# A change to a kernel

A Trainium2 kernel in raw Bass. Each change is traced through the code before it is run; then its result is given, and at the end why.

## The inputs

From the reference program:

~~~python
D_MODEL = 1024
BATCH = 1
SEQ = 512
DEPTH = 1
DEC_BATCH = 8
DEC_SEQ = 1
PAST_LEN = 2048
PAGE_SIZE = 128
MLA_HEADS = 8
D_NOPE = 128
D_ROPE = 64
D_QK = D_NOPE + D_ROPE
D_V = 128
D_LATENT = 512
ROPE_THETA = 10000.0
Q_BLOCK = 128
D_INNER = 2 * D_MODEL
SSM_HEADDIM = 64
SSM_HEADS = D_INNER // SSM_HEADDIM
SSM_GROUPS = 4
D_STATE = 128
CONV_W = 4
CONV_DIM = D_INNER + 2 * SSM_GROUPS * D_STATE
SSD_CHUNK = 128
PEER_HEADS = 8
N_KEYS = 128
N_EXPERTS = N_KEYS * N_KEYS
D_KEY = 256
PEER_TOPK = 16
TOK_BLOCK = 128
N_ADA = 6
EPS = 1e-6
IN_SPLITS = (MLA_HEADS * D_QK, D_LATENT, D_ROPE, D_INNER, CONV_DIM, SSM_HEADS, D_MODEL, D_MODEL)
IN_DIM = sum(IN_SPLITS)
IN_OFFSETS = tuple(int(v) for v in np.cumsum(IN_SPLITS)[:-1])
kernel_name = "hybrid_mla_ssd_peer_adaln_step"
~~~

The reference program's inputs, by name, type and shape:

~~~text
x_prompt: float32 [1, 512, 1024]
x_sample: float32 [8, 1, 1024]
c_prompt: float32 [1, 1024]
c_sample: float32 [8, 1024]
cache_ckv: float32 [1, 160, 128, 512]
cache_kpe: float32 [1, 160, 128, 64]
page_table: int32 [8, 16]
state_conv: float32 [1, 8, 3, 3072]
state_ssm: float32 [1, 8, 32, 64, 128]
w_ada: float32 [1, 1024, 6144]
b_ada: float32 [1, 6144]
g_mix: float32 [1, 1024]
w_in: float32 [1, 1024, 9312]
g_q: float32 [1, 192]
g_ckv: float32 [1, 512]
w_uk: float32 [1, 512, 8, 128]
w_uv: float32 [1, 512, 8, 128]
g_k: float32 [1, 192]
conv_w: float32 [1, 4, 3072]
conv_b: float32 [1, 3072]
dt_bias: float32 [1, 32]
a_log: float32 [1, 32]
d_skip: float32 [1, 32]
g_ssm: float32 [1, 2048]
w_br_a: float32 [1, 1024, 1024]
w_br_b: float32 [1, 2048, 1024]
w_out: float32 [1, 1024, 1024]
g_ffn: float32 [1, 1024]
peer_wq: float32 [1, 1024, 2048]
peer_keys1: float32 [1, 8, 128, 128]
peer_keys2: float32 [1, 8, 128, 128]
peer_u: float32 [1, 16384, 1024]
peer_v: float32 [1, 16384, 1024]
~~~

## The kernel

This version passes the check below. Parts that the changes do not touch are left out, as marked.

~~~python
from contextlib import ExitStack, contextmanager
import numpy as np
import concourse.bass as bass
from concourse import mybir
F32 = mybir.dt.float32
I32 = mybir.dt.int32
F32R = mybir.dt.float32r
U32 = mybir.dt.uint32
ALU = mybir.AluOpType
ACT = mybir.ActivationFunctionType
X = mybir.AxisListType.X
P = 128
D = 1024
KD = D // P
TP = 512
TS = 8
T = TP + TS
TT = TP // P
H = 8
NOPE, ROPE, DV, LAT = 128, 64, 128, 512
# ... lines 21 to 23 left out
NT = PAST // PAGE
DI, HD, SH, G, N = 2048, 64, 32, 4, 128
KI = DI // P
CD = DI + 2 * G * N
KC = CD // P
CW = 4
PH, NK, DK, TK = 8, 128, 256, 16
# ... lines 31 to 33 left out
HALF = T // 2
NEG = -1e30
C_Q, C_CKV, C_KPE, C_Z, C_XBC, C_DT, C_GA, C_GB = 0, 12, 16, 17, 33, 57, 58, 66
class Chain:
    def __init__(self, eng, sem):
        self.eng, self.sem, self.n = eng, sem, 0
# ... lines 40 to 43 left out
class Mem:
    def __init__(self, nc, ctx, tag):
        self.nc, self.ctx, self.tag = nc, ctx, tag
    def sb(self, name, shape, dt=F32):
        return self.ctx.enter_context(self.nc.sbuf_tensor(f"{self.tag}_{name}", shape, dt))
    def ps(self, name, shape, dt=F32):
        return self.ctx.enter_context(self.nc.psum_tensor(f"{self.tag}_{name}", shape, dt))
    def sem(self, name):
        return self.nc.alloc_semaphore(f"{self.tag}_{name}")
@contextmanager
def own_semaphores(nc):
    before = nc.snapshot_sems()
# ... lines 56 to 60 left out
def constants(nc, K):
    with ExitStack() as ctx:
        m = Mem(nc, ctx, "cst")
        filled, made = m.sem("filled"), m.sem("made")
        block = ctx.enter_context(nc.Block())
        @block.gpsimd
        def _(pool):
            for tile, value in ((K["ident"], 0.0), (K["ones"], 1.0), (K["bias"], 0.0), (K["keep"], 1.0),
                                (K["last"], 0.0), (K["eps"], EPS)):
                pool.memset(tile[:], value).then_inc(filled, 1)
            pool.wait_ge(filled, 6)
            pool.affine_select(out=K["ident"][:, :], in_=K["ident"][:, :], compare_op=ALU.not_equal, fill=1.0,
                               base=0, pattern=[[-1, P]], channel_multiplier=1).then_inc(made, 1)
            pool.affine_select(out=K["bias"][:, :], in_=K["bias"][:, :], compare_op=ALU.is_ge, fill=NEG,
                               base=0, pattern=[[-1, P]], channel_multiplier=1).then_inc(made, 1)
            pool.affine_select(out=K["keep"][:, :], in_=K["keep"][:, :], compare_op=ALU.is_ge, fill=0.0,
                               base=0, pattern=[[1, P]], channel_multiplier=-1).then_inc(made, 1)
            pool.affine_select(out=K["last"][:, :], in_=K["last"][:, :], compare_op=ALU.not_equal, fill=1.0,
                               base=-TS, pattern=[[0, P]], channel_multiplier=1).then_inc(made, 1)
            pool.wait_ge(made, 4)
# ... lines 81 to 99 stand in the diff
        if j >= self.banks:
            pe.wait_ge(self.copied, j + 1 - self.banks)
        for k in range(KD):
            q = k % 4
            last = pe.matmul(ps[WIDE * q:WIDE * q + WIDE, :], self.cT[:, k, :], self.w[:, b, k, :], start=(k < 4), stop=(k >= 4), skip_group_check=True)
        last.then_inc(self.multiplied, 1)
    def copy(self, act, j, ps):
        act.wait_ge(self.multiplied, j + 1)
        if j >= 2:
            act.wait_ge(self.summed, j - 1)
        act.activation(self.quarters[:, j % 2, :], ps, ACT.Copy).then_inc(self.copied, 1)
    def total(self, pe, j, ps):
        pe.wait_ge(self.copied, j + 1)
        if j >= self.banks:
            pe.wait_ge(self.added, j + 1 - self.banks)
        pe.matmul(ps[0:TS + 1, :], self.K["sum4"][:, :], self.quarters[:, j % 2, :], start=True, stop=True).then_inc(self.summed, 1)
    def add(self, dve, j, ps, out):
        dve.wait_ge(self.summed, j + 1)
        dve.wait_ge(self.bias_in[j % 2], 16 * (j // 2 + 1))
        dve.tensor_tensor(out, ps[0:TS + 1, :], self.bias[:, j % 2, :], ALU.add).then_inc(self.added, 1)
def conditioned(nc, A, K, S, h_hi, h_lo, ahead, W):
    with ExitStack() as ctx:
        m = Mem(nc, ctx, "ada")
        c_rows, rows = m.sb("c_rows", [TS + 1, D]), m.sb("rows", [TS + 1, 4, ADA_GROUP])
        NX = -(-(TT + 1) * D // T)
        x = S["x"][:, 0:NX, :].rearrange("p k t -> p (k t)")[:, 0:(TT + 1) * D].rearrange("p (t d) -> p t d", d=D)
        xT = S["x"][:, NX:NX + KD, :]
        squares, gain = m.sb("squares", [P, D]), m.sb("gain", [P, KD])
        ss, ms, rms, rstd = (m.sb(n, [P, TT + 1]) for n in ("ss", "ms", "rms", "rstd"))
        mul, add = m.sb("mul", [P, KD, TS + 1]), m.sb("add", [P, KD, TS + 1])
        psT, psM = m.ps("psT", [P, 2 * KD, TS + 1]), m.ps("psM", [P, KD, TS + 1])
        turned_row = lambda j, i: (psM if j % 2 == 0 else psT[:, KD:2 * KD, :])[:, 4 * (j // 2) + i, :]
        psA, psB, psX = m.ps("psA", [P, 2, 512]), m.ps("psB", [P, 2, 512]), m.ps("psX", [P, 2, 4, P])
        c_in, x_in, gain_in, ahead_in = m.sem("c_in"), m.sem("x_in"), m.sem("gain_in"), m.sem("ahead_in")
        turned, cT_ready, zeroed, made = m.sem("turned"), m.sem("cT_ready"), m.sem("zeroed"), m.sem("made")
        summed, meaned, rooted, inverted, normed = m.sem("summed"), m.sem("meaned"), m.sem("rooted"), m.sem("inverted"), m.sem("normed")
        x_turned, x_copied, rows_turned, moded, chain = m.sem("x_turned"), m.sem("x_copied"), m.sem("rows_turned"), m.sem("moded"), m.sem("chain")
# ... lines 137 to 143 stand in the diff
            sp.dma_start(c_rows[0:TS, :], A["c_sample"]).then_inc(c_in, 16)
            sp.dma_start(c_rows[TS:TS + 1, :], A["c_prompt"]).then_inc(c_in, 16)
            ada.load(sp, 0)
            sp.dma_start(x[:, 0:TT, :], A["x_prompt"].rearrange("b (t p) d -> p (b t) d", p=P)).then_inc(x_in, 16)
            sp.dma_start(x[0:TS, TT, :], A["x_sample"].rearrange("b t d -> (b t) d")).then_inc(x_in, 16)
            ada.load(sp, 1)
            sp.dma_start(gain[:, :], A["g_mix"].rearrange("l (k p) -> p (l k)", p=P), allow_slow_non_contiguous=True).then_inc(gain_in, 16)
            ada.load(sp, 2)
            ada.load(sp, 3)
            W.load(sp, 0, 1)
            for to, of in ahead:
                sp.dma_start(to, of).then_inc(ahead_in, 16)
            sp.wait_ge(ahead_in, 16 * len(ahead))
        @block.gpsimd
        def _(pool):
            pool.memset(K["cT"][:, :, :], 0.0).then_inc(zeroed, 1)
            W.round(pool, 0)
        @block.tensor
        def _(pe):
            def rows_part(j):
                ada.multiply(pe, j, psA[:, j % 2, :])
                ada.total(pe, j, psB[:, j % 2, :])
                pe.wait_ge(ada.added, j + 1)
# ... lines 167 to 191 left out
        def _(act):
# ... lines 193 to 203 left out
            for t, n in enumerate(tiles):
                act.activation(x[0:n, t, :], x[0:n, t, :], ACT.Copy, scale=rstd[0:n, t:t + 1]).then_inc(normed, 1)
            ada.copy(act, 2, psA[:, 0, :])
            def rounded_rows(first, end):
                for k in range(first, end):
                    act.wait_ge(h_made, k + 1)
                    act.activation(h_hi[:, k, :], xT[:, k, :], ACT.Copy).then_inc(rounded, 1)
# ... lines 211 to 214 left out
        def _(dve):
# ... lines 216 to 218 left out
            def scale_of(c):
# ... lines 220 to 222 left out
                dve.scalar_tensor_tensor(mul[:, at, :], psM[:, at, :], 1.0, gain[:, at].unsqueeze(2).to_broadcast([P, 4, TS + 1]), ALU.add, ALU.mult).then_inc(moded, 1)
# ... lines 224 to 226 left out
            def moved(c):
# ... lines 228 to 231 left out
                dve.tensor_tensor(xT[:, at, TP:T], xT[:, at, TP:T], add[:, at, 0:TS], ALU.add).then_inc(samples_made, 1)
# ... lines 233 to 245 left out
            dve.tensor_scalar(ms[:, 0:TT], ss[:, 0:TT], 1.0 / D, EPS, ALU.mult, ALU.add).then_inc(meaned, 1)
            dve.tensor_scalar(ms[0:TS, TT:NT_], ss[0:TS, TT:NT_], 1.0 / D, EPS, ALU.mult, ALU.add).then_inc(meaned, 1)
# ... lines 248 to 253 left out
            for t, n in enumerate(tiles):
# ... lines 255 to 262 left out
            W.lower(dve, 0)
# ... lines 264 to 267 left out
def lower(dve, hi, lo, x, hi_made, lo_made, value):
    dve.wait_ge(hi_made, value)
    dve.tensor_tensor(lo, x, hi.bitcast(F32), ALU.subtract).then_inc(lo_made, 1)
def products(pe, out, w_parts, x_parts, first, last):
    (w_hi, w_lo), (x_hi, x_lo) = w_parts, x_parts
    pe.matmul(out, w_hi, x_hi, start=first, stop=False)
# ... lines 274 to 305 stand in the diff
        for k in range(KD):
            for s in range(2):
                cols = slice(s * HALF, (s + 1) * HALF)
                last = products(pe, out[:, s, 0:HALF], (self.hi[:, c % 4, k, :], self.lo[:, c % 4, k, :]),
                                (h_hi[:, k, cols], h_lo[:, k, cols]), k == 0, k == KD - 1)
        last.then_inc(self.multiplied, 1)
def chunks_from(first, n):
    return [first + P * j for j in range(n)]
SCALE = float(DQK) ** -0.5
class Steps:
    def __init__(self, eng, sem, n, turn):
        self.eng, self.sem, self.size, self.base, self.n = eng, sem, n, turn * n, 0
# ... lines 318 to 326 left out
class AttentionInputs:
    def __init__(self, n, shared):
        self.v_space = n.sb("v", [P, 2 * KL * T])
        spaced = lambda at: self.v_space[:, at:at + KL * T].rearrange("p (k t) -> p k t", k=KL)
# ... lines 331 to 345 left out
    def load_latents(self, sp, A, proj):
        half = ROPE // 2
        sp.dma_start(self.raw, proj[C_CKV:C_CKV + KL].rearrange("c p t -> p c t")).then_inc(self.ckv_in, 16)
        sp.dma_start(self.g_ckv[:, :], A["g_ckv"].rearrange("l (k p) -> p (l k)", p=P), allow_slow_non_contiguous=True).then_inc(self.ckv_in, 16)
        sp.dma_start(self.w_uk, A["w_uk"].rearrange("l (k p) h d -> p (l k) (h d)", p=P)).then_inc(self.w_uk_in, 16)
        sp.dma_start(self.kpeT[:, :], proj[C_KPE, 0:ROPE, :]).then_inc(self.rope_in, 16)
        sp.dma_start(self.kpe_sw[0:half, :], proj[C_KPE, half:ROPE, :]).then_inc(self.rope_in, 16)
        sp.dma_start(self.kpe_sw[half:ROPE, :], proj[C_KPE, 0:half, :]).then_inc(self.rope_in, 16)
        for at in (0, ROPE):
# ... lines 355 to 367 left out
    def load_samples(self, sp, A, proj):
        half = ROPE // 2
        heads = proj.rearrange("c p t -> (c p) t")[0:H * DQK].rearrange("(h r) t -> r h t", h=H)
        sp.dma_start(self.qs_r[:], heads[NOPE:DQK, :, TP:T]).then_inc(self.qs_in, 16)
        sp.dma_start(self.qs_sw[0:half], heads[NOPE + half:DQK, :, TP:T]).then_inc(self.qs_in, 16)
        sp.dma_start(self.qs_sw[half:ROPE], heads[NOPE:NOPE + half, :, TP:T]).then_inc(self.qs_in, 16)
# ... lines 374 to 378 left out
def attention(nc, A, K, L, I, oT, spare, outs, yT, g_ssm):
    with ExitStack() as ctx:
# ... lines 381 to 393 left out
        top, shift, total, share = (m.sb(n, [P, TT]) for n in ("top", "shift", "total", "share"))
# ... lines 395 to 414 left out
        scored, shifted, exped, shared, p_turned, p_copied, weighed, kept = (m.sem(n) for n in (
            "scored", "shifted", "exped", "shared", "p_turned", "p_copied", "weighed", "kept"))
        stored, kpe_stored, chain = [m.sem(f"stored{b}") for b in range(2)], m.sem("kpe_stored"), m.sem("chain")
        block = ctx.enter_context(nc.Block())
        ident, ones = K["ident"], K["ones"]
        halves = lambda ap: ap.rearrange("p (s t) -> p s t", s=2)
        @block.sync
        def _(sp):
            sp.wait_ge(kpe_copied, 2)
            sp.dma_start(outs["kpe_p"][0, 0].rearrange("(t p) d -> p t d", p=P), kpe_tok[:, 0:TT, :]).then_inc(kpe_stored, 16)
            sp.dma_start(outs["kpe_s"][0, :, 0, :], kpe_tok[0:TS, TT, :]).then_inc(kpe_stored, 16)
            for t in range(TT):
                sp.wait_ge(c_copied, t + 1)
                sp.dma_start(outs["ckv_p"][0, 0, t * P:(t + 1) * P, :], by_token[:, t % 2, :]).then_inc(stored[t % 2], 16)
            sp.wait_ge(c_copied, NTL)
            sp.dma_start(outs["ckv_s"][0, :, 0, :], L["ckv_new"][:, :]).then_inc(kpe_stored, 16)
            sp.wait_ge(kpe_stored, 48)
            sp.wait_ge(stored[0], 32)
            sp.wait_ge(stored[1], 32)
        @block.gpsimd
        def _(pool):
            pool.memset(select[:, :, :], 0.0).then_inc(zeroed, 1)
            pool.memset(qs[:, :, :], 0.0).then_inc(zeroed, 1)
            pool.memset(mask[:, :, :], 0.0).then_inc(zeroed, 1)
            pool.wait_ge(zeroed, 3)
            pool.memset(select[:, 0, 0:1], 1.0).then_inc(made, 1)
            pool.memset(select[:, 1, 1:2], 1.0).then_inc(made, 1)
            pool.wait_ge(made, 2)
            pool.memset(select[0:ROPE, 2, 0:1], 1.0).then_inc(made, 1)
            pool.wait_ge(made, 3)
            pool.memset(select[ROPE:P, 2, 1:2], 1.0).then_inc(made, 1)
            pool.wait_ge(made, 4)
            pool.affine_select(out=mask[:, :, :], in_=mask[:, :, :], compare_op=ALU.is_equal, fill=NEG, base=0,
                               pattern=[[-1, TS], [0, H]], channel_multiplier=1).then_inc(made, 1)
# ... lines 449 to 697 left out
        def _(dve):
            then = Chain(dve, chain)
            wide = lambda ap, k: ap.unsqueeze(2).to_broadcast([ap.shape[0], ap.shape[1], k])
# ... lines 701 to 731 left out
                    then(dve.tensor_tensor(bank[q][:, w - P:w], bank[q][:, w - P:w], K["bias"][:, :], ALU.add))
# ... lines 733 to 808 left out
LAST = CW - 1 + TS
# ... lines 810 to 813 left out
def convolution(nc, A, K, S, W, FIRST, h_hi, h_lo, proj, outs, held):
    with ExitStack() as ctx:
# ... lines 816 to 820 left out
        rows_out = m.sb("rows_out", [LAST, 2, 512])
# ... lines 822 to 825 left out
        rows_stored = [m.sem(f"rows_stored{b}") for b in range(2)]
        rows_turned, rows_copied, stored = m.sem("rows_turned"), m.sem("rows_copied"), m.sem("stored")
        block = ctx.enter_context(nc.Block())
# ... lines 829 to 831 left out
        def _(sp):
            W.load(sp, 1, LAST_C + 2)
            sp.dma_start(outs["conv_s"][0, :, 0:CW - 2, :], A["state_conv"][0, :, 1:CW - 1, :]).then_inc(stored, 16)
            sp.wait_ge(drained, KC + 2)
            sp.dma_start(proj[C_KPE, 0:ROPE, :], y[ROPE:P, 0, :]).then_inc(stored, 16)
            sp.wait_ge(stored, 32)
        @block.gpsimd
        def _(pool):
            pool.memset(raw[:, :, 0:CW - 1], 0.0).then_inc(padded, 1)
            for c in range(1, LAST_C):
                W.round(pool, c)
            pool.memset(K["spread"][:, :], 1.0).then_inc(spread, 1)
            pool.wait_ge(spread, 1)
            pool.affine_select(out=K["spread"][:, :], in_=K["spread"][:, :], compare_op=ALU.is_ge, fill=0.0,
                               base=0, pattern=[[1, DI]], channel_multiplier=-HD).then_inc(spread, 1)
            pool.wait_ge(spread, 2)
            pool.affine_select(out=K["spread"][:, :], in_=K["spread"][:, :], compare_op=ALU.is_ge, fill=0.0,
                               base=HD - 1, pattern=[[-1, DI]], channel_multiplier=HD)
            W.round(pool, LAST_C)
            W.round(pool, LAST_C + 1)
# ... lines 852 to 868 left out
        def _(act):
# ... lines 870 to 872 left out
            for c in range(KC + 1):
                if c < KC:
# ... lines 875 to 882 left out
                    act.activation(y[:, s, 0:TP], raw[:, s, 0:TP], ACT.Identity, scale=params[:, c, NR:NR + 1],
                                   bias=params[:, c, b0:b0 + 1])
                    act.activation(y[:, s, TP:], params[:, c, 0:NR:CW - 1], ACT.Identity, scale=params[:, c, NR:NR + 1],
                                   bias=params[:, c, b0:b0 + 1]).then_inc(began, 1)
# ... lines 887 to 889 left out
                if c and c % 4 == 0:
                    g = c // 4 - 1
                    cols = slice(g * 512, (g + 1) * 512)
# ... lines 893 to 931 left out
def prompt_scan(nc, A, K, S, W, FIRST, h_hi, h_lo, proj, acs_dram, outs, shared):
# ... lines 933 to 935 left out
    with ExitStack() as ctx:
# ... lines 937 to 946 left out
        to_end, end = m.sb("to_end", [P, SH]), m.sb("end", [P, SH])
# ... lines 948 to 955 left out
        block = ctx.enter_context(nc.Block())
# ... lines 957 to 974 left out
        def _(sp):
            for q in range(4):
                sp.dma_start(heads_of(ce, q), acs_all[:, q * HP:(q + 1) * HP, 0:P].to_broadcast([P, HP, P])).then_inc(read_in[q], 16)
            W.load(sp, FIRST + 2, FIRST + GATES)
            for q in range(4):
                sp.wait_ge(out_copied, q + 1)
                sp.dma_start(outs["ssm_p"][0, 0].rearrange("(k a) p n -> (a p) k n", a=2)[:, 4 * q:4 * q + 4, :],
                             state_out[:, q % 2, :].rearrange("p (k n) -> p k n", k=4)).then_inc(stored[q % 2], 16)
            sp.wait_ge(stored[0], 32)
            sp.wait_ge(stored[1], 32)
        @block.gpsimd
        def _(pool):
            for n in range(2, GATES):
                W.round(pool, FIRST + n)
# ... lines 989 to 1073 left out
        def _(dve):
# ... lines 1075 to 1080 left out
            for c in range(TT):
# ... lines 1082 to 1121 left out
                view = lambda ap: ap.rearrange("p (h d) -> p h d", d=HD)
# ... lines 1123 to 1135 left out
def sample_scan(nc, A, K, S, W, FIRST, h_hi, h_lo, proj, acs_dram, outs):
    ORDER = 9
    with ExitStack() as ctx:
# ... lines 1139 to 1145 left out
        bias, a_log = m.sb("bias", [SH, 1]), m.sb("a_log", [SH, 1])
# ... lines 1147 to 1151 left out
        NR_ = 2 * TS + 1
        rates_in, rates, dtx = m.sb("rates_in", [SH, NR_]), m.sb("rates", [P, KI, NR_]), m.sb("dtx", [P, KI, TS])
        y = m.sb("y", [P, KI, TS])
        psS, psB = m.ps("psS", [P, KI, NR_]), m.ps("psB", [P, 2, 512])
        wide = m.sb("wide", [P, 2 * G, P])
# ... lines 1157 to 1163 left out
        block = ctx.enter_context(nc.Block())
# ... lines 1165 to 1169 left out
        def _(sp):
            sp.dma_start(bias[:, :], A["dt_bias"].rearrange("l h -> h l")).then_inc(loaded, 16)
            sp.dma_start(a_log[:, :], A["a_log"].rearrange("l h -> h l")).then_inc(loaded, 16)
            sp.dma_start(rates_in[:, 2 * TS:], A["d_skip"].rearrange("l h -> h l")).then_inc(loaded, 16)
            W.load(sp, FIRST + 2, LAST_C + 2)
        @block.scalar
        def _(act):
# ... lines 1177 to 1182 left out
            for c, chunk in enumerate(CHUNKS):
# ... lines 1184 to 1188 left out
                act.dma_start(proj[chunk], out[:, c % 2]).then_inc(out_stored[c % 2], 16)
# ... lines 1190 to 1244 left out
        def _(dve):
# ... lines 1246 to 1252 left out
            dve.tensor_scalar(x[:, :], S["dt_raw"][:, :], bias[:, :], None, ALU.add).then_inc(biased, 1)
# ... lines 1254 to 1283 left out
            for b in range(TS):
                at = {seq: c for c, seq in sequence_at.items()}[b]
                dve.tensor_copy(wide[:, :, :], S["x"][:, XB:XB + 2 * G, TP + b:TP + b + 1].to_broadcast([P, 2 * G, P])).then_inc(widened, 1)
# ... lines 1287 to 1290 left out
                for g in range(G):
                    ks = slice(4 * g, 4 * g + 4)
# ... lines 1293 to 1298 left out
                for g in range(G):
                    ks = slice(4 * g, 4 * g + 4)
# ... lines 1301 to 1308 left out
def gated_norm(nc, A, K, S, proj, I):
    with ExitStack() as ctx:
# ... lines 1311 to 1317 left out
        gated, squared, added, rooted, chain = (m.sem(n) for n in ("gated", "squared", "added", "rooted", "chain"))
        gain_in = m.sem("gain_in")
        block = ctx.enter_context(nc.Block())
        @block.sync
        def _(sp):
            sp.dma_start(S["g_ssm"][:, :], A["g_ssm"].rearrange("l (k p) -> p (l k)", p=P), allow_slow_non_contiguous=True).then_inc(gain_in, 16)
            for k in range(KI):
                if k >= NB:
                    sp.wait_ge(gated, k - NB + 1)
                sp.dma_start(z[:, k % NB, :], proj[C_Z + k]).then_inc(z_in[k % NB], 16)
            I.load_queries(sp, A, proj)
        @block.gpsimd
        def _(pool):
            I.load_latents(pool, A, proj)
            I.load_samples(pool, A, proj)
        @block.scalar
        def _(act):
            for k in range(KI):
                act.wait_ge(gated, k + 1)
                if k >= NS:
                    act.wait_ge(added, k - NS + 1)
                act.activation(sq[:, k % NS, :], S["x"][:, k, :], ACT.Square).then_inc(squared, 1)
            act.wait_ge(added, KI)
            act.activation(rstd, ps[:, :, 0:HALF], ACT.Sqrt, scale=1.0 / DI, bias=K["eps"][:, :]).then_inc(rooted, 1)
        @block.tensor
        def _(pe):
            for k in range(KI):
                pe.wait_ge(squared, k + 1)
                for s in range(2):
                    last = pe.matmul(ps[:, s, 0:HALF], K["ones"][:, :], sq[:, k % NS, s * HALF:(s + 1) * HALF],
                                     start=(k == 0), stop=(k == KI - 1))
                last.then_inc(added, 1)
        @block.vector
        def _(dve):
            then = Chain(dve, chain)
            for k in range(KI):
                dve.wait_ge(z_in[k % NB], 16 * (k // NB + 1))
                dve.tensor_tensor(S["x"][:, k, :], S["x"][:, k, :], z[:, k % NB, :], ALU.mult).then_inc(gated, 1)
            dve.wait_ge(rooted, 1)
            then(dve.reciprocal(rstd, rstd))
# ... lines 1358 to 1440 stand in the diff
                dve.wait_ge(gated, d + 1)
# ... lines 1442 to 1450 stand in the diff
PAGE_LAG = 5
FIRST_PAGE, PAGE_SPAN = 62, 376
PAGE_AHEAD = 14
PE_EVERY = 8
UNITS, PARTS = TT * PH, 16
NSLOT, EXTRA = TT * SL, TK // 2
PAGES = TS * NT
QW = H
WX = QW + H * NOPE + QW
# ... lines 1460 to 1462 left out
def search_buffers(m):
    pairs = m.sb("pairs", [P, 2, TK, TK])
    return {"s2": m.sb("s2", [P, 2, NK]), "v": m.sb("v16", [P, 2, TK]), "at": m.sb("at", [P, 2, TK], U32),
# ... lines 1466 to 1468 left out
            "exps": m.sb("exps", [P, TK]), "total": m.sb("total", [P, 1]),
            "count_i": m.sb("count_i", [P, TK], I32), "count": m.sb("count", [P, TK])}
def search_part(dve, find, found, shifted, exped, chosen, i, p, s, ids, gate):
    s2, v, at, at_f, cand, cand2, best, j, part, part_f, hot, picked, exps, total, count = (find[k] for k in (
        "s2", "v", "at", "at_f", "cand", "cand2", "best", "j", "part", "part_f", "hot", "picked", "exps", "total", "count"))
    flat = lambda tile: tile[:, :, :].rearrange("p a b -> p (a b)")
    wide = [P, 2, TK, TK]
# ... lines 1476 to 1490 left out
    elif p == 4:
        dve.tensor_copy(at_f[:, :, :], at[:, :, :])
        dve.tensor_tensor(cand[:, :, :], v[:, 0, :].unsqueeze(2).to_broadcast([P, TK, TK]),
                          v[:, 1, :].unsqueeze(1).to_broadcast([P, TK, TK]), ALU.add).then_inc(found, 1)
# ... lines 1495 to 1509 left out
    elif p == 11:
        dve.tensor_tensor(hot[:, :, :, :], part_f[:, :, :].unsqueeze(3).to_broadcast(wide),
                          count[:, :].unsqueeze(1).unsqueeze(1).to_broadcast(wide), ALU.is_equal).then_inc(found, 1)
    elif p == 12:
        dve.tensor_tensor(hot[:, :, :, :], hot[:, :, :, :], at_f[:, :, :].unsqueeze(2).to_broadcast(wide), ALU.mult).then_inc(found, 1)
    elif p == 13:
        dve.tensor_reduce(picked[:, :, :], hot[:, :, :, :], X, ALU.add).then_inc(found, 1)
    elif p == 14:
        dve.scalar_tensor_tensor(ids, picked[:, 0, :], float(NK), picked[:, 1, :], ALU.mult, ALU.add).then_inc(chosen, 1)
        dve.wait_ge(exped, i + 1)
        dve.reciprocal(total[:, :], total[:, :]).then_inc(found, 1)
    else:
        dve.tensor_scalar(gate, exps[:, :], total[:, :], None, ALU.mult).then_inc(found, 1)
def experts(nc, A, K, L, parts, shared, D_, outs):
    with ExitStack() as ctx:
# ... lines 1525 to 1547 left out
        mT = shared[:, :].rearrange("p (k t) -> p k t", k=KD)
# ... lines 1549 to 1572 left out
        quarters = (o_raw, e.sb("quarter", [P, 512]))
# ... lines 1574 to 1590 left out
        S = m.sem
# ... lines 1592 to 1606 left out
        (turned, copied, keyed, drained, q_set, meaned, rooted, topped, top_turned, diag8_made, top_spread, lowered, exped_p,
# ... lines 1608 to 1618 left out
        block = ctx.enter_context(nc.Block())
        u_rows, v_rows = A["peer_u"].rearrange("l e d -> (l e) d"), A["peer_v"].rearrange("l e d -> (l e) d")
        wide = lambda name: A[name].rearrange("l (k p) n -> p (l k) n", p=P)
# ... lines 1622 to 1646 left out
        end = [page_slot[(q + 1) * NT - 1] + PAGE_LAG for q in range(TS)]
# ... lines 1648 to 1673 left out
        def _(sp):
# ... lines 1675 to 1691 left out
            def rows_out(t):
# ... lines 1693 to 1781 left out
        def _(pe):
# ... lines 1783 to 1800 left out
            def choose(n):
                tiles = steps[n][1]
                cols = slice(tiles[0] * P, (tiles[-1] + 1) * P)
# ... lines 1804 to 1852 left out
            def page_bank(g, j):
                b, odd = g // NT, g // NT % 2
                lo, hi = ((QW * odd, 392), (392, 776), (776, WX - QW * (1 - odd)))[j]
# ... lines 1856 to 2005 left out
        def _(act):
# ... lines 2007 to 2023 left out
            def scores_copy(n):
# ... lines 2025 to 2028 left out
                for ts in score_groups[n]:
                    lo, c = ts[0], ts[0] // 2
                    cols = slice(lo % 2 * 2 * NK, (lo % 2 + len(ts)) * 2 * NK)
# ... lines 2032 to 2187 left out
        def _(dve):
# ... lines 2189 to 2227 left out
            def add(x):
                t, r = x // SL, x % VR
                c = coef[:, t % 2, x % SL:x % SL + 1]
                dve.wait_ge(v_in[r], 16 * (x // VR + 1))
                if x % SL == 0:
                    after(dve, y_made, t)
                    dve.tensor_scalar(acc[:, :], v[:, r, :], c, None, ALU.mult).then_inc(v_used[r], 1)
                else:
                    before = x - 1 - by_pe(x - 1)
                    dve.wait_ge(v_used[before % VR], before // VR + 1)
                    dve.scalar_tensor_tensor(acc[:, :], v[:, r, :], c, acc[:, :], ALU.mult, ALU.add).then_inc(v_used[r], 1)
# ... lines 2239 to 2248 left out
            for x in range(XEND):
# ... lines 2250 to 2259 left out
                if x == 31:
                    for b in range(2):
                        cols = slice(0, QW) if b == 0 else slice(WX - QW, WX)
                        lower(dve, wx_hi[:, :, cols], wx_lo[:, :, cols], L["q_lat"][:, :, b, :], q_set, q_low, b + 1)
                if x - 3 in queries_at:
                    b = queries_at[x - 3]
                    cols = slice(0, QW) if b % 2 == 0 else slice(WX - QW, WX)
                    lower(dve, wx_hi[:, :, cols], wx_lo[:, :, cols], L["q_lat"][:, :, b, :], q_set, q_low, b + 1)
                for q in ending(x, 0):
                    dve.wait_ge(drained, 3 * NT * (q + 1))
                    dve.tensor_tensor(rstd[:, :, :], ss[:, q % 2], kss[:, q % 2].unsqueeze(2).to_broadcast([P, NT, H]), ALU.add).then_inc(meaned, 1)
# ... lines 2271 to 2281 left out
                for q in ending(x, 8):
                    dve.wait_ge(top_spread, q + 1)
                    dve.tensor_tensor(s[:, :, 0:H], s[:, :, 0:H], psO[:, 128:128 + H].unsqueeze(1).to_broadcast([P, NT + 1, H]), ALU.subtract).then_inc(lowered, 1)
# ... lines 2285 to 2287 left out
                for q in ending(x, 12):
                    dve.wait_ge(sums_spread, q + 1)
                    dve.reciprocal(share[:, :], psO[:, 0:H]).then_inc(shared, 1)
                for q in ending(x, 19):
                    dve.wait_ge(o_turned, q + 1)
                    dve.wait_ge(shared, q + 1)
                    dve.tensor_tensor(L["o_lat"][:, q, :].rearrange("p (k h) -> p k h", h=H), psO[:, 0:KL * H].rearrange("p (k h) -> p k h", h=H),
                                      share[:, :].unsqueeze(1).to_broadcast([P, KL, H]), ALU.mult).then_inc(o_made, 1)
# ... lines 2296 to 2300 left out
                if x == TAIL + 9:
                    dve.wait_ge(merged, 1)
                    dve.tensor_tensor(mT_s[:, :, 0:TS], bank[3][:, 0:KD * TS].rearrange("p (k b) -> p k b", k=KD), parts["gate_a"][:, :, :], ALU.mult).then_inc(chain, 1)
                    then.n += 1
                if x == TAIL + 10:
                    dve.wait_ge(chain, then.n)
                    dve.tensor_tensor(mT_s[:, :, 0:TS], mT_s[:, :, 0:TS], parts["b"][:, :, :], ALU.add).then_inc(ms_made, 1)
# ... lines 2308 to 2317 left out
                if x == TAIL + 19:
                    dve.wait_ge(squared_s, 1)
                    dve.tensor_scalar(ms_s[:, :], ss_s[:, :], 1.0 / D, EPS, ALU.mult, ALU.add).then_inc(meaned_s, 1)
# ... lines 2321 to 2335 left out
                if x == SAMPLE_SEARCH + PARTS // 2:
                    dve.wait_ge(found, PARTS * (UNITS + 1))
                    for lo, hi, cols in ((0, P // 2, slice(0, EXTRA)), (P // 2, P, slice(EXTRA, TK))):
                        dve.tensor_copy(ids_half[lo:hi, :], ids_s[lo:hi, cols]).then_inc(halved, 1)
# ... lines 2340 to 2352 left out
                if x >= GS + 3 and (x - GS - 3) % GS == 0:
# ... lines 2354 to 2360 left out
                    elif g < (NSLOT + EXTRA) // GS:
# ... lines 2362 to 2364 left out
                        dve.tensor_tensor(coefs[:, k:k + GS, :], mine[:, :].unsqueeze(1).to_broadcast([P, GS, TS]),
                                          coef_s[:, k:k + GS].unsqueeze(2).to_broadcast([P, GS, TS]), ALU.mult).then_inc(weighted_s, 1)
# ... lines 2367 to 2378 left out
def step(nc, A, outs, D_):
    with ExitStack() as whole:
        m = Mem(nc, whole, "all")
        K = {name: m.sb(name, shape) for name, shape in (
            ("ident", [P, P]), ("ones", [P, P]), ("eps", [P, 1]))}
        L = {"q_lat": m.sb("q_lat", [P, KL, TS, H]), "q_rope": m.sb("q_rope", [ROPE, TS, H]), "new": m.sb("new", [TS, TS, H]),
             "ckv_new": m.sb("ckv_new", [TS, LAT]), "o_lat": m.sb("o_lat", [P, TS, KL * H])}
        shared = m.sb("shared", [P, KD * TP])
        parts = {"gate_a": m.sb("gate_a", [P, KD, TS]), "b": m.sb("part_b", [P, KD, TS])}
        with ExitStack() as front:
            front.enter_context(own_semaphores(nc))
            m = Mem(nc, front, "frt")
# ... lines 2391 to 2396 stand in the diff
            with ExitStack() as part:
                part.enter_context(own_semaphores(nc))
# ... lines 2399 to 2405 stand in the diff
                                                   (held[n_state + CW:n_state + CW + 1, :], A["conv_b"])], W)
                with ExitStack() as steps:
                    o = Mem(nc, steps, "stx")
                    K["spread"] = o.sb("spread", [SH, DI])
                    S["dt_raw"] = o.sb("dt_raw", [SH, T])
                    convolution(nc, A, K, S, W, at_conv, h_hi, h_lo, D_["proj"], outs, held)
                    sample_scan(nc, A, K, S, W, at_step, h_hi, h_lo, D_["proj"], D_["acs"], outs)
                prompt_scan(nc, A, K, S, W, at_scan, h_hi, h_lo, D_["proj"], D_["acs"], outs, shared)
            oT = S["x"][:, KI:KC, :].rearrange("p k t -> p (k t)")
            with ExitStack() as part:
                part.enter_context(own_semaphores(nc))
# ... lines 2417 to 2423 stand in the diff
def copies(nc, tag, pairs, name):
    with ExitStack() as ctx:
        done = Mem(nc, ctx, tag).sem(name)
        block = ctx.enter_context(nc.Block())
        @block.sync
        def _(sp):
            for to, of in pairs:
                sp.dma_start(to, of).then_inc(done, 16)
            sp.wait_ge(done, 16 * len(pairs))
def store(nc, tag, pairs):
    copies(nc, tag, [(to, of[:]) for to, of in pairs], "stored")
def load(nc, tag, pairs):
    copies(nc, tag, [(to[:], of) for to, of in pairs], "loaded")
_INS = ['x_prompt', 'x_sample', 'c_prompt', 'c_sample', 'cache_ckv', 'cache_kpe', 'page_table', 'state_conv', 'state_ssm',
        'w_ada', 'b_ada', 'g_mix', 'w_in', 'g_q', 'g_ckv', 'w_uk', 'w_uv', 'g_k', 'conv_w', 'conv_b', 'dt_bias', 'a_log',
        'd_skip', 'g_ssm', 'w_br_a', 'w_br_b', 'w_out', 'g_ffn', 'peer_wq', 'peer_keys1', 'peer_keys2', 'peer_u', 'peer_v']
_OUTS = [('y_p', (1, TP, D)), ('y_s', (TS, 1, D)), ('ckv_p', (1, 1, TP, LAT)), ('kpe_p', (1, 1, TP, ROPE)),
# ... lines 2441 to 2448 left out
def kernel(**inputs):
# ... lines 2450 to 2454 left out
    arrays, A = {}, {}
    def give(name, a):
        arrays[f"in_{name}"] = a
        A[name] = nc.dram_tensor(f"in_{name}", a.shape, _mybir.dt.from_np(a.dtype), kind="ExternalInput").ap()
# ... lines 2459 to 2463 left out
    outs = {name: nc.dram_tensor(f"out_{name}", shape, F32, kind="ExternalOutput").ap() for name, shape in _OUTS}
    D_ = {name: nc.dram_tensor(f"keep_{name}", shape, dt, kind="Internal").ap() for name, shape, dt in (
# ... lines 2466 to 2470 left out
~~~

## The check

Each version is built for the chip and then run in the instruction-level simulator with its race detector on. The run must end, and the outputs must be finite and agree with the reference within bounds. A version can fail by a data race, a semaphore race, a deadlock, NaN or inf, wrong values, a read of memory that it has not written, or a refusal by the build. The simulator fills memory that was never written with NaN and refuses most reads of bytes that still belong to an earlier tile. The race detector takes semaphore waits and drains, with what follows from them, as order. Queue order serves between TensorE's matmuls and transposes, except in the row-tile case below; on another engine it does not order a compute instruction's write after an earlier compute instruction's read, whatever the distance. It also counts as data races, when nothing orders them, two engines on one PSUM bank and 32-partition quadrant, reads included; two matmuls from different row tiles of one tiling mode into one bank and quadrant; and two Pool instructions in which different Q7 cores both read or both write the same 16 partitions, the cores being counted from each operand's start partition. A wait on an engine's compute instruction covers its earlier compute instructions. Most reads of SBUF or PSUM bytes last written under another tensor's name are refused, padding included.

## Change 1, to the kernel above

~~~diff
--- before.py
+++ after.py
@@ -81,19 +81,19 @@
 WIDE = 32
 ADA_GROUP = 512
 class AdaWeights:
-    def __init__(self, nc, m, A, K, columns, banks):
-        self.A, self.K, self.columns, self.banks = A, K, columns, banks
+    def __init__(self, nc, m, A, K, columns, banks, group):
+        self.A, self.K, self.columns, self.banks, self.group = A, K, columns, banks, group
         self.cT = K["cT"]
-        self.w = m.sb("w_ada", [P, 2, KD, ADA_GROUP])
-        self.quarters, self.bias = m.sb("quarters", [P, 2, ADA_GROUP]), m.sb("bias", [TS + 1, 2, ADA_GROUP])
+        self.w = m.sb("w_ada", [P, 2, KD, group])
+        self.quarters, self.bias = m.sb("quarters", [P, 2, group]), m.sb("bias", [TS + 1, 2, group])
         self.w_in, self.bias_in = [m.sem(f"ada_in{b}") for b in range(2)], [m.sem(f"bias_in{b}") for b in range(2)]
         self.multiplied, self.copied, self.summed, self.added = (m.sem("ada_" + n) for n in ("multiplied", "copied", "summed", "added"))
     def load(self, sp, j):
         at, b = self.columns[j], j % 2
         if j >= 2:
             sp.wait_ge(self.added, j - 1)
-        sp.dma_start(self.w[:, b], self.A["w_ada"].rearrange("l (k p) n -> p (l k) n", p=P)[:, :, at:at + ADA_GROUP]).then_inc(self.w_in[b], 16)
-        sp.dma_start(self.bias[:, b, :], self.A["b_ada"][:, at:at + ADA_GROUP].to_broadcast([TS + 1, ADA_GROUP])).then_inc(self.bias_in[b], 16)
+        sp.dma_start(self.w[:, b], self.A["w_ada"].rearrange("l (k p) n -> p (l k) n", p=P)[:, :, at:at + self.group]).then_inc(self.w_in[b], 16)
+        sp.dma_start(self.bias[:, b, :], self.A["b_ada"][:, at:at + self.group].to_broadcast([TS + 1, self.group])).then_inc(self.bias_in[b], 16)
     def multiply(self, pe, j, ps):
         b = j % 2
         pe.wait_ge(self.w_in[b], 16 * (j // 2 + 1))
@@ -137,7 +137,7 @@
         samples_made, h_made, rounded, h_split = m.sem("samples_made"), m.sem("h_made"), m.sem("rounded"), m.sem("h_split")
         NT_ = TT + 1
         tiles = [P] * TT + [TS]
-        ada = AdaWeights(nc, m, A, K, [D, 0, D + ADA_GROUP, ADA_GROUP], 2)
+        ada = AdaWeights(nc, m, A, K, [D, 0, D + ADA_GROUP, ADA_GROUP], 2, ADA_GROUP)
         block = ctx.enter_context(nc.Block())
         @block.sync
         def _(sp):
@@ -274,32 +274,32 @@
     pe.matmul(out, w_hi, x_lo, start=False, stop=False)
     return pe.matmul(out, w_lo, x_hi, start=False, stop=last)
 class ProjectionWeights:
-    def __init__(self, nc, n, A, columns):
-        self.view, self.columns = A["w_in"].rearrange("l (k p) n -> p (l k) n", p=P), columns
+    def __init__(self, nc, n, chunks):
+        self.chunks = chunks
         self.w, self.hi, self.lo = n.sb("w", [P, 2, KD, P]), n.sb("w_hi", [P, 4, KD, P], F32R), n.sb("w_lo", [P, 4, KD, P], F32R)
         self.w_in, self.halves_in = [n.sem(f"w_in{b}") for b in range(2)], n.sem("halves_in")
         self.rounded, self.lowered, self.multiplied = (n.sem(k) for k in ("rounded", "lowered", "multiplied"))
     def load(self, sp, first, end):
-        for c in range(first, min(end, len(self.columns))):
+        for c in range(first, min(end, len(self.chunks))):
             if c >= 2:
                 sp.wait_ge(self.lowered, c - 1)
-            at = self.columns[c]
-            if isinstance(at, tuple):
+            of = self.chunks[c]
+            if isinstance(of, tuple):
                 for j in range(2):
-                    sp.dma_start(self.w[:, c % 2, :, j * ROPE:(j + 1) * ROPE], self.view[:, :, at[j]:at[j] + ROPE]).then_inc(self.halves_in, 16)
+                    sp.dma_start(self.w[:, c % 2, :, j * ROPE:(j + 1) * ROPE], of[j]).then_inc(self.halves_in, 16)
             else:
-                sp.dma_start(self.w[:, c % 2], self.view[:, :, at:at + P]).then_inc(self.w_in[c % 2], 16)
+                sp.dma_start(self.w[:, c % 2], of).then_inc(self.w_in[c % 2], 16)
     def round(self, pool, c):
-        if c < len(self.columns):
-            if isinstance(self.columns[c], tuple):
+        if c < len(self.chunks):
+            if isinstance(self.chunks[c], tuple):
                 pool.wait_ge(self.halves_in, 32)
             else:
-                pool.wait_ge(self.w_in[c % 2], 16 * sum(not isinstance(at, tuple) for at in self.columns[c % 2:c + 1:2]))
+                pool.wait_ge(self.w_in[c % 2], 16 * sum(not isinstance(of, tuple) for of in self.chunks[c % 2:c + 1:2]))
             if c >= 4:
                 pool.wait_ge(self.multiplied, c - 3)
             pool.tensor_copy(self.hi[:, c % 4], self.w[:, c % 2]).then_inc(self.rounded, 1)
     def lower(self, dve, c):
-        if c < len(self.columns):
+        if c < len(self.chunks):
             lower(dve, self.hi[:, c % 4], self.lo[:, c % 4], self.w[:, c % 2], self.rounded, self.lowered, c + 1)
     def product(self, pe, out, c, h_hi, h_lo):
         pe.wait_ge(self.lowered, c + 1)
@@ -1358,83 +1358,117 @@
             dve.wait_ge(gain_in, 16)
 WQ = 2 * P
 BIG = -3.0e38
-def merge(nc, A, K, proj, oT, yT, mT, parts, ada_dram):
+def merge(nc, A, K, proj, x, x_lo, mT, parts, ada_dram):
     with ExitStack() as ctx:
         m = Mem(nc, ctx, "mrg")
-        wa, wb = m.sb("wa", [P, 2, H, P]), m.sb("wb", [P, 2, KI, P])
+        GROUP = ADA_GROUP // 2
+        ROWS = 4 * D // GROUP
+        x_hi = m.sb("x_hi", [P, KC, T], F32R)
+        wide = lambda name: A[name].rearrange("l (k p) n -> p (l k) n", p=P)
+        W = ProjectionWeights(nc, m, [wide(name)[:, k:k + KD, d * P:(d + 1) * P] for d in range(KD) for name, k in (("w_br_a", 0), ("w_br_b", 0), ("w_br_b", KD))])
         gate, part = m.sb("gate", [P, 2, 2, T]), m.sb("part", [P, 2, TP])
-        rows_out = m.sb("rows_out", [TS + 1, 2, ADA_GROUP])
+        rows_out = m.sb("rows_out", [TS + 1, 2, GROUP])
         psA, psB = m.ps("psA", [P, 2, 512]), m.ps("psB", [P, 2, 2, 512])
         psC, psD = m.ps("psC", [P, 512]), m.ps("psD", [P, 512])
-        wa_in, wb_in, gate_in = ([m.sem(f"{n}{b}") for b in range(2)] for n in ("wa_in", "wb_in", "gate_in"))
-        opened, multiplied, gated, parted, used = (m.sem(n) for n in ("opened", "multiplied", "gated", "parted", "used"))
+        gate_in = [m.sem(f"gate_in{b}") for b in range(2)]
+        rounded, lowered, opened, gated, parted, used = (m.sem(n) for n in ("x_rounded", "x_lowered", "opened", "gated", "parted", "used"))
         rows_stored = [m.sem(f"rows_stored{b}") for b in range(2)]
-        ada = AdaWeights(nc, m, A, K, [2 * D + ADA_GROUP * j for j in range(KD)], 1)
+        ada = AdaWeights(nc, m, A, K, [2 * D + GROUP * j for j in range(ROWS)], 1, GROUP)
+        ORDER = list(range(KI, KC)) + list(range(KI))
+        width = lambda k: TP if k >= KI else T
         block = ctx.enter_context(nc.Block())
         @block.sync
         def _(sp):
             for d in range(KD):
-                b, at = d % 2, slice(d * P, (d + 1) * P)
-                if d >= 2:
-                    sp.wait_ge(multiplied, d - 1)
-                sp.dma_start(wa[:, b], A["w_br_a"].rearrange("l (k p) n -> p (l k) n", p=P)[:, :, at]).then_inc(wa_in[b], 16)
-                sp.dma_start(wb[:, b], A["w_br_b"].rearrange("l (k p) n -> p (l k) n", p=P)[:, :, at]).then_inc(wb_in[b], 16)
+                b = d % 2
+                W.load(sp, 3 * d, 3 * d + 3)
                 if d >= 2:
                     sp.wait_ge(used, d - 1)
                 for j, c in enumerate((C_GA, C_GB)):
                     sp.dma_start(gate[:, b, j, :], proj[c + d]).then_inc(gate_in[b], 16)
-                if d:
-                    ada.load(sp, d - 1)
-            ada.load(sp, KD - 1)
+                ada.load(sp, 2 * d)
+                ada.load(sp, 2 * d + 1)
+        @block.gpsimd
+        def _(pool):
+            for c in range(3 * KD):
+                W.round(pool, c)
         @block.tensor
         def _(pe):
+            def branch(c, outs, first, ks):
+                pe.wait_ge(W.lowered, c + 1)
+                for k in range(KD):
+                    if c < 3:
+                        pe.wait_ge(lowered, KD * c + k + 1)
+                    for out, cols in outs:
+                        last = products(pe, out, (W.hi[:, c % 4, k, :], W.lo[:, c % 4, k, :]), (x_hi[:, ks + k, cols], x_lo[:, ks + k, cols]),
+                                        first and k == 0, not first and k == KD - 1 or ks == KI and k == KD - 1)
+                last.then_inc(W.multiplied, 1)
             for d in range(KD):
                 b = d % 2
-                pe.wait_ge(wa_in[b], 16 * (d // 2 + 1))
+                halves = [(psB[:, b, s, 0:HALF], slice(s * HALF, (s + 1) * HALF)) for s in range(2)]
                 if d >= 2:
                     pe.wait_ge(used, d - 1)
-                for k in range(H):
-                    pe.matmul(psA[:, b, :], wa[:, b, k, :], oT[:, k, :], start=(k == 0), stop=(k == H - 1))
+                branch(3 * d, [(psA[:, b, :], slice(0, TP))], True, KI)
                 if d:
-                    ada.total(pe, d - 1, psD[:, :])
-                pe.wait_ge(wb_in[b], 16 * (d // 2 + 1))
-                for k in range(KI):
-                    for s in range(2):
-                        last = pe.matmul(psB[:, b, s, 0:HALF], wb[:, b, k, :], yT[:, k, s * HALF:(s + 1) * HALF], start=(k == 0), stop=(k == KI - 1))
-                last.then_inc(multiplied, 1)
-                ada.multiply(pe, d, psC[:, :])
-            ada.total(pe, KD - 1, psD[:, :])
+                    ada.total(pe, 2 * d - 1, psD[:, 0:GROUP])
+                ada.multiply(pe, 2 * d, psC[:, 0:GROUP])
+                branch(3 * d + 1, halves, True, 0)
+                ada.total(pe, 2 * d, psD[:, 0:GROUP])
+                ada.multiply(pe, 2 * d + 1, psC[:, 0:GROUP])
+                branch(3 * d + 2, halves, False, KD)
+            ada.total(pe, ROWS - 1, psD[:, 0:GROUP])
         @block.scalar
         def _(act):
-            def store_rows(j):
-                at = 2 * D + ADA_GROUP * j
+            def store_row(j):
+                at = 2 * D + GROUP * j
                 act.wait_ge(ada.added, j + 1)
-                act.dma_start(ada_dram[:, at:at + ADA_GROUP], rows_out[:, j % 2, :]).then_inc(rows_stored[j % 2], 16)
+                act.dma_start(ada_dram[:, at:at + GROUP], rows_out[:, j % 2, :]).then_inc(rows_stored[j % 2], 16)
+            def copy_row(j):
+                ada.copy(act, j, psC[:, 0:GROUP])
+                if j >= 2:
+                    store_row(j - 2)
+            def round_x(first, end):
+                for k in ORDER[first:end]:
+                    act.activation(x_hi[:, k, 0:width(k)], x[:, k, 0:width(k)], ACT.Copy).then_inc(rounded, 1)
+            round_x(0, 2 * KD)
             for d in range(KD):
                 b = d % 2
+                copy_row(2 * d)
+                if d == 0:
+                    round_x(2 * KD, KC)
                 act.wait_ge(gate_in[b], 32 * (d // 2 + 1))
                 act.activation(gate[:, b], gate[:, b], ACT.Sigmoid).then_inc(opened, 1)
-                if d:
-                    ada.copy(act, d - 1, psC[:, :])
-                if d >= 2:
-                    store_rows(d - 2)
-            ada.copy(act, KD - 1, psC[:, :])
-            store_rows(KD - 2)
-            store_rows(KD - 1)
+                copy_row(2 * d + 1)
+            store_row(ROWS - 2)
+            store_row(ROWS - 1)
             for b in range(2):
-                act.wait_ge(rows_stored[b], 16 * (KD // 2))
+                act.wait_ge(rows_stored[b], 16 * (ROWS // 2))
         @block.vector
         def _(dve):
             def add_row(j):
                 if j >= 2:
                     dve.wait_ge(rows_stored[j % 2], 16 * (j // 2))
-                ada.add(dve, j, psD[0:TS + 1, :], rows_out[:, j % 2, :])
+                ada.add(dve, j, psD[0:TS + 1, 0:GROUP], rows_out[:, j % 2, :])
+            def split_x(first, end):
+                for n, k in enumerate(ORDER[first:end]):
+                    at = slice(0, width(k))
+                    lower(dve, x_hi[:, k, at], x_lo[:, k, at], x[:, k, at], rounded, lowered, first + n + 1)
+            for c in range(3):
+                split_x(KD * c, KD * c + 2)
+                W.lower(dve, c)
+                split_x(KD * c + 2, KD * c + KD)
             for d in range(KD):
                 b = d % 2
                 gate_b = gate[:, b, 1, :]
                 halves = lambda ap: ap.rearrange("p (s t) -> p s t", s=2)
+                if d:
+                    add_row(2 * d - 1)
+                W.lower(dve, 3 * d + 3)
+                W.lower(dve, 3 * d + 4)
+                add_row(2 * d)
+                W.lower(dve, 3 * d + 5)
                 dve.wait_ge(opened, d + 1)
-                dve.wait_ge(multiplied, d + 1)
+                dve.wait_ge(W.multiplied, 3 * d + 3)
                 dve.tensor_tensor(halves(gate_b), psB[:, b, :, 0:HALF], halves(gate_b), ALU.mult).then_inc(gated, 1)
                 dve.tensor_tensor(part[:, b, :], psA[:, b, :], gate[:, b, 0, 0:TP], ALU.mult).then_inc(parted, 1)
                 dve.tensor_copy(parts["gate_a"][:, d, :], gate[:, b, 0, TP:])
@@ -1442,9 +1476,7 @@
                 dve.tensor_copy(parts["b"][:, d, :], gate_b[:, TP:])
                 dve.wait_ge(parted, d + 1)
                 dve.tensor_tensor(mT[:, d, :], part[:, b, :], gate_b[:, 0:TP], ALU.add).then_inc(used, 1)
-                if d:
-                    add_row(d - 1)
-            add_row(KD - 1)
+            add_row(ROWS - 1)
 GS = 4
 UR, VR, NPG = 4, 8, 24
 LAG, BEHIND = 8, 4
@@ -2391,6 +2423,8 @@
             K.update({name: m.sb(name, shape) for name, shape in (
                 ("bias", [P, P]), ("keep", [P, P]), ("last", [TS + 1, P]), ("cT", [P, KD, WIDE]), ("sum4", [P, TS + 1]))})
             constants(nc, K)
+            with ExitStack() as later:
+                x_lo = Mem(nc, later, "mrg").sb("x_lo", [P, KC, T], F32R)
             S = {"x": m.sb("x", [P, KC, T]), "skip": m.sb("skip", [P, KI]), "g_ssm": m.sb("g_ssm", [P, KI]),
                  "acs": m.sb("acs", [SH, T]), "dt": m.sb("dt", [SH, T]), "a": m.sb("a", [SH, 1]), "decay_s": m.sb("decay_s", [SH, TS]),
                  "dt_tok": m.sb("dt_tok", [P, TT, SH]), "acs_tok": m.sb("acs_tok", [P, TT, SH])}
@@ -2399,7 +2433,8 @@
                 n = Mem(nc, part, "inp")
                 h_hi, h_lo = n.sb("h_hi", [P, KD, T], F32R), n.sb("h_lo", [P, KD, T], F32R)
                 columns, (at_conv, at_step, at_scan) = projection_columns()
-                W = ProjectionWeights(nc, n, A, columns)
+                view = A["w_in"].rearrange("l (k p) n -> p (l k) n", p=P)
+                W = ProjectionWeights(nc, n, [tuple(view[:, :, a:a + ROPE] for a in at) if isinstance(at, tuple) else view[:, :, at:at + P] for at in columns])
                 held, n_state = S["x"][:, KC - 6:KC, :].rearrange("p k t -> p (k t)")[:, 0:CD], TS * (CW - 1)
                 conditioned(nc, A, K, S, h_hi, h_lo, [(held[0:n_state, :], A["state_conv"].rearrange("l b w c -> (l b w) c")),
                                                    (held[n_state:n_state + CW, :], A["conv_w"].rearrange("l w c -> (l w) c")),
@@ -2417,7 +2452,7 @@
                 I = AttentionInputs(Mem(nc, part, "mla"), shared)
                 gated_norm(nc, A, K, S, D_["proj"], I)
                 attention(nc, A, K, L, I, oT, S["x"][:, KI:KC, :], outs, S["x"][:, 0:KI, :], S["g_ssm"])
-            merge(nc, A, K, D_["proj"], S["x"][:, KI:KC, 0:TP], S["x"][:, 0:KI, :], shared[:, :].rearrange("p (k t) -> p k t", k=KD), parts, D_["ada"])
+            merge(nc, A, K, D_["proj"], S["x"], x_lo, shared[:, :].rearrange("p (k t) -> p k t", k=KD), parts, D_["ada"])
         with ExitStack() as part:
             part.enter_context(own_semaphores(nc))
             experts(nc, A, K, L, parts, shared, D_, outs)
~~~

### Trace

1. The hunks, in order.
   - `AdaWeights` takes `group`, which sizes `w_ada`, `quarters`, `bias` and both DMAs.
   - `conditioned` passes `ADA_GROUP`, so nothing there changes size.
   - `ProjectionWeights` takes ready source slices (`chunks`) in place of columns.
   - `merge` is rebuilt. It gains `x_hi`, an `x_lo` passed in, 24 weight chunks split into hi and lo, 16 ada rows of 256 columns, and a Pool stream. `wa`, `wb`, `wa_in`, `wb_in` and the old `multiplied` go.
   - `step` allocates `x_lo` in a stack that closes at once, builds the chunk list, and passes `S["x"]` and `x_lo`.

2. What bytes does `x_lo` hold? `later` closes before `S` is built, and the first entry of `S` is `"x": m.sb("x", [P, KC, T])`. Both have 24·520·4 = 49920 bytes per partition. With scoped allocation that frees on exit, `x_lo` lies exactly on `S["x"]`. The step `x_lo[k] = x[k] - x_hi[k]` is therefore in place, element on element.
   - ACT reads `x[k]` in `round_x`. DVE overwrites it only after `dve.wait_ge(hi_made, value)` with value first+n+1, counted in the same `ORDER`.
   - No later line reads `x[k]` by the old name. Chunk k' is still last written as `x` when it is read.
   - PE reads `x_lo[k]` only where DVE wrote it: columns 0:512 for k≥16 and 0:520 below. The names agree.

3. Space at `merge`, per partition.
   - Outer tensors: 512+512+4+1024+256+256+2048+1024+16384+256+256 = 22532.
   - Front constants: 512·3+1024+36 = 2596.
   - `S`: 49920+64+64+2080+2080+4+32+512+512 = 55268. The subtotal is 80396.
   - Merge: `x_hi` 49920, `w` 8192, `w_hi` and `w_lo` 32768, `gate` 8320, `part` 4096, `rows_out` 2048, `w_ada` 16384, `quarters` and `bias` 4096, together 125824.
   - The total is 206220. The Trainium skill's SBUF page leaves about 208 KiB usable, so about 6,600 bytes remain. PSUM is 2+4+1+1 = 8 banks.

4. Shapes and chunk order. `w_br_a` has 8 k-tiles and `w_br_b` has 16, so the slices 0:8, 0:8 and 8:16 exist. Chunk 3d pairs with `ks=KI`, 3d+1 with 0, and 3d+2 with KD. `psA[:, b, :]` takes 512 columns, one bank; each half takes 260 in its own bank. The operands are F32R on both sides, as in `product`. ACT writes `x_hi`, Pool writes `w_hi`, and DVE writes both lo tensors.

5. Accumulation flags. For chunk 3d, start is at k=0 and stop at k=7 through `ks == KI and k == KD - 1`. Chunk 3d+1 starts and never stops. Chunk 3d+2 has first False, so it never starts, and it stops at k=7. Could the ada matmuls between them clear the psB bits? They go to psC and psD, and the PSUM page of the Trainium skill limits a start's clearing to its own bank, so the partial sums survive.

6. The x waits on PE. For c=0 the wait is k+1, and ORDER[k]=16+k matches ks=16. For c=1 the wait is 9+k, and ORDER[8+k]=k. For c=2 the wait is 17+k, and ORDER[16+k]=8+k. For c≥3 the earlier waits cover everything.

7. Weight buffers. `load(c)` waits `lowered` ≥ c-1, so chunk c-2 is read by DVE and, through its wait on `rounded`, by Pool. `w_in[c%2]` is awaited at 16·(c//2+1), and only one DMA per semaphore is in flight. `round(c)` waits `multiplied` ≥ c-3, so the products of c-4 are done before `hi[c%4]` changes. `lo[c%4]` follows through `rounded`. There are 24 rounds, and `lower(24)` and above are skipped by `if c < len(self.chunks)`.

8. Is the start free of deadlock?
   - ACT rounds 16 tiles, then waits for ada row 0. PE reaches `multiply(0)` after branch 0, which needs x_lowered 8 and W.lowered 1. DVE gives both from the first 8 rounded tiles.
   - SP reaches `ada.load(0)` after `W.load(2)`, which waits W.lowered 1.
   - DVE blocks at `split_x(16, 18)` until ACT has copied row 0. That copy needs nothing later from DVE, so it moves.

9. Trip d=1. SP load 3 waits lowered 2, load 4 waits 3, and load 5 waits 4, given by DVE in d=0 (`W.lower(3)`). `round(4)` needs multiplied 1 and `round(5)` needs 2. `add_row(0)` needs `total(0)`, which is after branch 1. `ada.load(2)` waits added 1, given in d=0. `ada.load(3)` waits added 2, from `add_row(1)` at the head of DVE's d=1. That needs PE `total(1)` after branch 3, whose W.lowered 4 exists. SP then goes to loads 6 to 8, which DVE's `W.lower(6)` onward needs. No cycle.

10. General trip d. `add_row(2d-1)` comes before DVE asks for chunk 3d+3, so SP has passed `ada.load(2d+1)`. `add_row(2d)` waits for the store of row 2d-2. ACT issues that store after copying row 2d, which needs `multiply(2d)`; PE places this before branch 3d+1. `W.lower(3d+5)` needs multiplied 3d+2, which is branch 3d+1. `opened` d+1 needs only gates that SP already issued. At d=7 the lowers vanish, row 15 is added after the loop, ACT stores rows 14 and 15, and each `rows_stored` reaches 128.

11. Ada buffers with one bank. `multiply(j)` waits copied j before writing psC, and `total(j)` waits added j before psD. `copy(j)` waits summed j-1 before reusing `quarters`. `load(j)` waits added j-1, which covers weights and bias. `rows_out` is guarded by 16·(j//2). The columns 2048+256j for j up to 15 end at 6144.

12. Which orders left with the old waits? PE still waits `used` ≥ d-1 before writing psA and psB of that parity. DVE waits W.multiplied 3d+3, so its write of `part[b]` follows the d-2 read through `used`, PE and that wait. The gate DMA waits `used` too. ACT's Sigmoid waits for that DMA.

13. Names and semaphores. `mrg_rounded` and `mrg_x_rounded` are distinct, as are the lowered pair, and `mrg_x_lo` has no twin. The tuple chunk keeps its two `of[j]` DMAs and the wait of 32. Pool copies all start at partition 0 over 128 partitions, so each Q7 core keeps its own rows. Whether a left-out line uses `W.columns` is not visible.

14. No fault was found. The riskiest access is DVE writing `x_lo` over `S["x"]`. It is closed by `dve.wait_ge(hi_made, value)` against ACT's reads and by `pe.wait_ge(lowered, KD * c + k + 1)` before PE's. What remains open is the placement of `x_lo` by the allocator and the slack of about 6,600 bytes. The forecast is a pass.

Verdict before the run: it passes the check (chance of passing: 84 in 100).

### Result

The version passed the check. It also gave the right result on a Trainium2 chip.

## Why change 1 passed

A near version deadlocked:

~~~text
DeadlockException: Deadlock detected!
simulate(): machine quiescent with 10 timeline(s) still parked — deadlock:
  Core 0: DVE waits for PL, PL waits for SP, SP waits for DVE.
  Core 0: DVE is stuck at I-10034 (TensorTensor, kernel.py:270): mrg_rounded (Sem105) is 6 and must be >= 7. PL I-8563 (TensorCopy, kernel.py:300) would add 1, but comes 1 instruction after I-8562, where PL is stuck; 17 more instructions would add to it.
  Core 0: PL is stuck at I-8562 (EventSemaphore, just before kernel.py:300): mrg_w_in0 (Sem102) is 48 and must be >= 64. SP I-8456 (DMACopy, kernel.py:291) would add 16, but comes 2 instructions after I-8453, where SP is stuck; 8 more instructions would add to it.
[cut]
~~~

From that version to this one:

~~~diff
--- before.py
+++ after.py
@@ -1462,7 +1462,7 @@
                 gate_b = gate[:, b, 1, :]
                 halves = lambda ap: ap.rearrange("p (s t) -> p s t", s=2)
-                W.lower(dve, 3 * d + 3)
                 if d:
                     add_row(2 * d - 1)
+                W.lower(dve, 3 * d + 3)
                 W.lower(dve, 3 * d + 4)
                 add_row(2 * d)
~~~

The place most easily broken is the order of DVE's stream at the head of trip d in `merge`. SP reads one queue: `W.load(sp, 3 * d, 3 * d + 3)`, the gates, then `ada.load(sp, 2 * d)` and `ada.load(sp, 2 * d + 1)`. The last waits for `added` ≥ 2d, which `add_row(2 * d - 1)` gives. Chunk 3d+3 stands behind it on SP.

In this version `add_row(2 * d - 1)` precedes `W.lower(dve, 3 * d + 3)`, so SP can pass first.

The near version lowered first. At d = 1 DVE waits in `W.lower(6)` for `mrg_rounded` ≥ 7, where it is 6. Pool's round of chunk 6 waits for `mrg_w_in0` ≥ 64 (chunks 0, 2, 4 and 6), where it is 48. SP's DMA of chunk 6 comes after `ada.load(sp, 3)`, which needs `added` ≥ 2 from `add_row(1)`, standing behind DVE's wait. The message gives the ring DVE, PL, SP, DVE. Its printed part does not name SP's semaphore, so `added` is likely, from the code.

The rule comes from the code and the message: each engine's stream stops at its first unmet wait, so a wait must not stand before the increment it depends on through other queues.

The trace in hindsight. Step 9 decided it: it runs d = 1 and finds that `ada.load(3)` waits for added 2, "from `add_row(1)` at the head of DVE's d=1", before chunks 6 to 8 are asked for. Step 10 carries the same order to every d, which is exactly the line the near version had moved. The recounts hold: 206220 bytes with about 6,600 left, 8 banks, 24 rounds, 128 on each `rows_stored`, 6144 as the end of the last row's columns. The result settles two open doubts: that the allocator places `x_lo` acceptably over `S["x"]` within the space, and that no left-out line breaks on the missing `W.columns` of step 13.

To carry over. When one DMA queue carries two interleaved buffer streams, check for each trip that the consumer frees the buffer awaited by the earlier load before it waits for data from the load queued behind it.
